# SBUF layout of the kernel: start offsets of the weight ring and of the turn-in phase's combination buffers

A Trainium2 kernel in raw Bass, reviewed for correctness before it was run.

## The reference

~~~python
import jax, jax.numpy as jnp
from jax import lax
import numpy as np
D_MODEL = 1024
BATCH = 1
SEQ = 512
DEPTH = 1
GLA_HEADS = 4
GLA_QK = D_MODEL // 2
GLA_V = D_MODEL
GLA_DK = GLA_QK // GLA_HEADS
GLA_DV = GLA_V // GLA_HEADS
GLA_LOWRANK = 16
GLA_LOGIT_NORM = 16.0
HGRN_EXPAND = 128
HGRN_HEADS = D_MODEL // HGRN_EXPAND
HGRN_K = D_MODEL
HGRN_V = D_MODEL
HGRN_DV = HGRN_V // HGRN_HEADS
D_FF = ((8 * D_MODEL // 3 + 255) // 256) * 256
CONV_W = 3
CHUNK = 64
EPS = 1e-6
IN_SIZES = (GLA_QK, GLA_QK, GLA_V, GLA_V, GLA_LOWRANK,
            HGRN_K, HGRN_K, HGRN_V, HGRN_V, D_MODEL, D_MODEL)
D_IN = sum(IN_SIZES)
kernel_name = "hybrid_gla_hgrn2_convffn_adaln"
def rmsnorm(x, w):
    x32 = x.astype(jnp.float32)
    return x32 * lax.rsqrt(jnp.mean(x32 * x32, axis=-1, keepdims=True) + EPS) * w.astype(jnp.float32)
def chunk_gated_linear_attn(q, k, v, log_g, scale):
    B, T, H, dk = q.shape
    dv = v.shape[-1]
    N = T // CHUNK
    def blk(t):
        return t.astype(jnp.float32).reshape(B, N, CHUNK, H, t.shape[-1]).transpose(0, 3, 1, 2, 4)
    q, k, v, log_g = blk(q) * scale, blk(k), blk(v), blk(log_g)
    b = jnp.cumsum(log_g, axis=3)
    b_ref = b[..., CHUNK // 2 - 1:CHUNK // 2, :]
    b_last = b[..., -1:, :]
    causal = jnp.tril(jnp.ones((CHUNK, CHUNK), dtype=bool))
    scores = jnp.einsum('bhnik,bhnjk->bhnij', q * jnp.exp(b - b_ref), k * jnp.exp(b_ref - b))
    scores = jnp.where(causal, scores, 0.0)
    o_intra = jnp.einsum('bhnij,bhnjv->bhniv', scores, v)
    chunk_state = jnp.einsum('bhnjk,bhnjv->bhnkv', k * jnp.exp(b_last - b), v)
    chunk_decay = jnp.exp(b_last[..., 0, :])
    def step(S, inp):
        d, u = inp
        return d[..., None] * S + u, S
    _, S_prev = lax.scan(step, jnp.zeros((B, H, dk, dv), jnp.float32),
                         (jnp.moveaxis(chunk_decay, 2, 0), jnp.moveaxis(chunk_state, 2, 0)))
    S_prev = jnp.moveaxis(S_prev, 0, 2)
    o_inter = jnp.einsum('bhnik,bhnkv->bhniv', q * jnp.exp(b), S_prev)
    return (o_intra + o_inter).transpose(0, 2, 3, 1, 4).reshape(B, T, H, dv)
def token_mixer(h, w_in, w_gk2, b_gk2, gla_norm_w, lb, hgrn_norm_w, w_out):
    B, T, _ = h.shape
    proj = h @ w_in
    idx = np.cumsum(np.array(IN_SIZES))[:-1].tolist()
    gq, gk, gv, gg, glr, hq, hf, hi, hg, ma, mb = jnp.split(proj, idx, axis=-1)
    def heads(t, n):
        return t.reshape(B, T, n, t.shape[-1] // n)
    log_alpha = jax.nn.log_sigmoid((glr @ w_gk2 + b_gk2).astype(jnp.float32)) / GLA_LOGIT_NORM
    o_a = chunk_gated_linear_attn(heads(gq, GLA_HEADS), heads(gk, GLA_HEADS), heads(gv, GLA_HEADS),
                                  heads(log_alpha, GLA_HEADS), GLA_DK ** -0.5)
    y_a = (rmsnorm(o_a, gla_norm_w) * jax.nn.silu(heads(gg, GLA_HEADS))).reshape(B, T, GLA_V)
    sf = jax.nn.sigmoid(hf.astype(jnp.float32))
    f = lb + (1.0 - lb) * sf
    key = (1.0 - lb) * jax.nn.sigmoid(-hf.astype(jnp.float32))
    o_b = chunk_gated_linear_attn(heads(jax.nn.silu(hq), HGRN_HEADS), heads(key, HGRN_HEADS),
                                  heads(hi, HGRN_HEADS), heads(jnp.log(f), HGRN_HEADS), HGRN_EXPAND ** -0.5)
    y_b = (rmsnorm(o_b, hgrn_norm_w) * jax.nn.silu(heads(hg, HGRN_HEADS))).reshape(B, T, HGRN_V)
    merged = jax.nn.sigmoid(ma) * y_a + jax.nn.sigmoid(mb) * y_b
    return merged @ w_out
def conv_ffn(h, w_up, conv_w, conv_b, w_down):
    u = h @ w_up
    u = lax.conv_general_dilated(u, conv_w[:, None, :].astype(u.dtype), window_strides=(1,),
                                 padding=[(CONV_W - 1, 0)],
                                 dimension_numbers=('NWC', 'WIO', 'NWC'),
                                 feature_group_count=2 * D_FF) + conv_b
    gate, up = jnp.split(u, 2, axis=-1)
    return (jax.nn.silu(gate) * up) @ w_down
def setup_inputs(seed: int = 0) -> dict:
    key = jax.random.key(seed)
    ks = jax.random.split(key, 20)
    def nrm(k, shape, scale):
        return jax.random.normal(k, shape, jnp.float32) * scale
    return {
        "x": nrm(ks[0], (BATCH, SEQ, D_MODEL), 1.0),
        "c": nrm(ks[1], (BATCH, D_MODEL), 1.0),
        "w_ada": nrm(ks[2], (DEPTH, D_MODEL, 6 * D_MODEL), 0.5 * D_MODEL ** -0.5),
        "b_ada": nrm(ks[3], (DEPTH, 6 * D_MODEL), 0.02),
        "norm_mix_w": 1.0 + nrm(ks[4], (DEPTH, D_MODEL), 0.02),
        "w_in": nrm(ks[5], (DEPTH, D_MODEL, D_IN), D_MODEL ** -0.5),
        "w_gk2": nrm(ks[6], (DEPTH, GLA_LOWRANK, GLA_QK), GLA_LOWRANK ** -0.5),
        "b_gk2": nrm(ks[7], (DEPTH, GLA_QK), 0.1),
        "gla_norm_w": 1.0 + nrm(ks[8], (DEPTH, GLA_DV), 0.02),
        "hgrn_lb": nrm(ks[9], (DEPTH + 1, HGRN_K), 0.1),
        "hgrn_norm_w": 1.0 + nrm(ks[10], (DEPTH, HGRN_DV), 0.02),
        "w_out": nrm(ks[11], (DEPTH, D_MODEL, D_MODEL), D_MODEL ** -0.5),
        "norm_ffn_w": 1.0 + nrm(ks[12], (DEPTH, D_MODEL), 0.02),
        "w_up": nrm(ks[13], (DEPTH, D_MODEL, 2 * D_FF), D_MODEL ** -0.5),
        "conv_w": nrm(ks[14], (DEPTH, CONV_W, 2 * D_FF), CONV_W ** -0.5),
        "conv_b": nrm(ks[15], (DEPTH, 2 * D_FF), 0.02),
        "w_down": nrm(ks[16], (DEPTH, D_FF, D_MODEL), D_FF ** -0.5),
        "final_norm_w": 1.0 + nrm(ks[17], (D_MODEL,), 0.02),
    }
def reference(x, c, w_ada, b_ada, norm_mix_w, w_in, w_gk2, b_gk2, gla_norm_w, hgrn_lb,
              hgrn_norm_w, w_out, norm_ffn_w, w_up, conv_w, conv_b, w_down, final_norm_w):
    out_dtype = x.dtype
    lb_all = jnp.cumsum(jax.nn.softmax(hgrn_lb.astype(jnp.float32), axis=0), axis=0)
    c_act = jax.nn.silu(c.astype(jnp.float32))
    h_res = x
    for l in range(DEPTH):
        ada = c_act @ w_ada[l] + b_ada[l]
        sh_a, sc_a, g_a, sh_f, sc_f, g_f = [t[:, None, :] for t in jnp.split(ada, 6, axis=-1)]
        h = rmsnorm(h_res, norm_mix_w[l]) * (1.0 + sc_a) + sh_a
        h_res = h_res + g_a * token_mixer(h, w_in[l], w_gk2[l], b_gk2[l], gla_norm_w[l],
                                          lb_all[l], hgrn_norm_w[l], w_out[l])
        h = rmsnorm(h_res, norm_ffn_w[l]) * (1.0 + sc_f) + sh_f
        h_res = h_res + g_f * conv_ffn(h, w_up[l], conv_w[l], conv_b[l], w_down[l])
    return rmsnorm(h_res, final_norm_w).astype(out_dtype)
_drawn_inputs = setup_inputs
def setup_inputs(seed=0):
    import zlib
    import numpy as np
    out = dict(_drawn_inputs(seed))
    spreads = {}
    factors = {'b_ada': 2.736,
     'norm_mix_w': 8.0,
     'w_gk2': 2.728,
     'b_gk2': 8.0,
     'gla_norm_w': 27.145,
     'hgrn_lb': 8.0,
     'hgrn_norm_w': 22.985,
     'norm_ffn_w': 22.748,
     'conv_b': 21.99,
     'final_norm_w': 8.503}
    for name, (base, spread) in spreads.items():
        noise = np.random.default_rng([zlib.crc32(name.encode()), seed]).standard_normal(out[name].shape)
        drawn = base * np.exp(spread * noise) if base else spread * noise
        out[name] = __import__('jax').numpy.asarray(drawn.astype(out[name].dtype))
    for name, factor in factors.items():
        out[name] = (out[name] * factor).astype(out[name].dtype)
    return out
~~~

## The kernel before

This version passed the check below.

Parts that the change does not touch are left out, as marked.

~~~python
from contextlib import ExitStack
import concourse.bass as bass
from concourse import mybir
F32 = mybir.dt.float32
F32R = mybir.dt.float32r
BF16 = mybir.dt.bfloat16
U32 = mybir.dt.uint32
ALU = mybir.AluOpType
ACT = mybir.ActivationFunctionType
P = 128
D = 1024
T = 512
KT = D // P
TT = T // P
CHUNK = 64
NCH = T // CHUNK
GROUPS = 4
D_FF = 2816
FT = D_FF // P
GLA_QK, GLA_V, LOWRANK = 512, 1024, 16
GLA_DV = GLA_V // GROUPS
HGRN_DV = 128
LOGIT_NORM = 16.0
SCALE2 = 1.0 / 128
EPS = 1e-6
GQ, GK, GV, GG = 0, GLA_QK, 2 * GLA_QK, 2 * GLA_QK + GLA_V
GLR = GG + GLA_V
HQ = GLR + LOWRANK
HF, HI, HG, MA, MB = (HQ + i * D for i in range(1, 6))
VALUES = [(GV, 256), (GV + P, 256), (HI, 256), (HI + P, 256)]
REST = [(HF, 256), (HF + P, 256), (GG, 256), (GG + P, 256), (MA, 256), (MA + P, 256),
        (HQ, 256), (HQ + P, 256), (HG, 256), (HG + P, 256), (MB, 256), (MB + P, 256)]
UNITS = [(GQ, P), (GK, P)] + VALUES + REST
NU = len(UNITS)
S_A, S_HQ, S_B = 8, 12, 14
RING, RAW = 6, 3
AHEAD = 4
PIECES = KT // 2
QUADS = [("A", 0), ("A", 1), ("A", 2), ("B", 0), ("B", 1), ("B", 2)]
PAIRS = len(QUADS) // 2
G11, GS1, GS2, GS4, GS3, G21, GA22 = range(7)
G_PASSES = ([(0, G11), (0, G21), (1, G11)] + [(0, p) for p in (GS1, GS2, GS4, GS3)] + [(1, G21), (0, GA22)]
            + [(1, p) for p in (GS1, GS2, GS4, GS3)] + [(2, G11), (1, GA22)]
            + [(2, p) for p in (GS1, GS2, GS4, GS3, G21, GA22)])
G_UNITS = [(q, p, i) for q, p in G_PASSES for i in range(2)]
NG = len(G_UNITS)
G_TILES = [(q, p, b) for q, p in G_PASSES if p in (GS4, GS3, G21, GA22) for b in range(2)]
NT = len(G_TILES)
G_STASHED = (G11, GS1, GS2)
G_SUM = 4
G_BLOCK = {G11: 0, GS1: 0, GS2: G_SUM, GA22: G_SUM, GS3: 1, GS4: 2, G21: 3}
G_PLACES = ((0, 2, 3, 1, 0), (4, 2, 3, 1, 0), (1, 2, 3, 0, 1))
G_FREED = {(1, 3): (0, G21), (1, 2): (0, GS4), (1, 1): (0, GS3), (2, 0): (1, G21), (2, 2): (1, GS4), (2, 1): (1, GS3),
           (2, 3): (1, GA22)}
G_X, G_Y, G_Z = ((6, 7), (4, 5), (6, 7)), (0, 1), (2, 3)
LEFT0 = 4
RUNS = ((0, 1, 6, 7, 12, 13), tuple(range(8)) + (12, 13), tuple(range(8)) + (12, 13), tuple(range(NU)))
EXEC = [(g, n) for g in range(GROUPS) for n in RUNS[g]]
SPLIT_AT = ({1: ((0, 6),), 6: ((0, 7), (1, 2)), 7: ((0, 12), (1, 3)), 12: ((0, 13), (1, 4)), 13: ((1, 0), (1, 1))},
            {0: ((1, 5),), 1: ((1, 6),), 2: ((1, 7),), 6: ((2, 2),), 7: ((1, 12), (2, 3)), 12: ((1, 13), (2, 4)),
             13: ((2, 0), (2, 1))},
            {0: ((2, 5),), 1: ((2, 6),), 2: ((2, 7),), 6: ((3, 2),), 7: ((2, 12), (3, 3)), 12: ((2, 13), (3, 4)),
             13: ((3, 0), (3, 1))},
            {0: ((3, 5),), 1: ((3, 6),), 2: ((3, 7),), 6: ((3, 8), (3, 9), (3, 10)), 7: ((3, 11),), 8: ((3, 12),),
             9: ((3, 13),), 12: ((3, 14), (3, 15), (3, 16)), 13: ((3, 17),), 14: ((4, 0),), 15: ((4, 1),)})
SPLITS = [(0, 0), (0, 1)] + [m for g in range(GROUPS) for n in RUNS[g] for m in SPLIT_AT[g].get(n, ())]
FIRST = PIECES + NG
U_OUT = FIRST + len(EXEC)
U_UP = U_OUT + KT
U_DOWN = U_UP + 2 * FT
assert U_OUT % RING == 0 and sorted(SPLITS[:-2]) == sorted(EXEC)
B_PROJ, B_MISC, B_STATE, B_O = 0, 2, 4, 6
V_BANKS = (0, 1, 4, 5)
OUT_BANKS = (0, 1, 4, 5)
LAST_BANKS = (5, 3)
SUM_BANK = 0
TAKE_AFTER = (1, 3)
MISC_Z = 2
MISC_T = (2, 2, 3)
MISC_S = (3, 3, 2)
O_B = (6, 7, 2, 3)
GROUP_STATES = 3 * (TT - 1)
CARRIED = (TT - 1) * P
EARLY, EARLIER = 3 * P, 2 * P
M_LO = (3, 3, 4, 4, 4, 4, 5, 6)
V_BADA, V_NMIX, V_NFFN, V_CONVB, V_LB, V_BGK = 0, 48, 56, 64, 108, 124
V_TAP0, V_TAP1, V_TAP2 = 128, 172, 256
SUMS_AFTER = {0: 1, 2: 2, 4: 3}
TURN_IN = {1: 1, 3: 2, 5: 3}
X_DVE = 2 * (TT - 1)
NP = FT // 2
COLS = D // 2
TOKS = T // 2
PASSES = ("11x11", "s1xt1", "s2xt2", "s4x22", "s3xt3", "12x21", "22xt4")
P11, PT1, PT2, P22, PT3, P21, PT4 = range(7)
WU = (NP + 1) // 2
DOWN = [(p, i) for p in (P11, PT1, PT2, P22, PT3, P21, PT4) for i in range(WU)]
ND = len(DOWN)
LAST = ND - 3
A_RANGES = ((0, 4), (4, 8), (8, NP))
A_RANGES_FIRST = ((2, 4), (4, 8), (8, NP))
A_SLOTS = 4
BANKS_X, BANKS_Y, BANKS_Z = (6, 7), (2, 3), (4, 5)
BANKS_OF = {P11: BANKS_X, PT1: BANKS_Y, PT2: BANKS_X, P22: BANKS_Y, PT3: BANKS_X, P21: BANKS_Z, PT4: BANKS_X}
OPENS = (P11, PT1, P21)
def pairs(i):
    return range(2 * i, min(2 * i + 2, NP))
def place(p, i):
    return DOWN.index((p, i))
def a_units():
    out = []
    for j, (p, i) in enumerate(DOWN):
        for q, (k0, k1) in enumerate(A_RANGES_FIRST if p == P11 else A_RANGES):
            if k0 // 2 == i:
                out.append((p, q, k0, k1, j, place(p, (k1 - 1) // 2)))
    return out
A_UNITS = a_units()
A_AT = {(p, k): m for m, (p, q, k0, k1, j0, j1) in enumerate(A_UNITS) for k in range(k0, k1)}
A_OF = {(p, q): m for m, (p, q, k0, k1, j0, j1) in enumerate(A_UNITS)}
FOLDS = ((P11, 0, 0, True), (PT1, 1, 1, False), (PT2, 0, 1, False), (P22, 0, 1, False), (PT3, 1, 1, False),
         (P21, 0, 0, True))
FOLD_AT = {place(p, WU - 1) + RING: n for n, (p, i, half, plus) in enumerate(FOLDS)}
WEIGHED = [(0, 1), (1, 1), (2, 1), (3, 1), (0, 0), (1, 0), (2, 0), (3, 0)]
def slot(u):
    return u % RING
def raw_slot(u):
    return (u - FIRST) % RAW
def raw_count(u):
    return (u - FIRST) // RAW + 1
def exec_of(g, n):
    return FIRST + EXEC.index((g, n))
def split_of(g, n):
    return FIRST + SPLITS.index((g, n))
def quad_of(n):
    for q in (2, S_A, S_B):
        if q <= n < q + 4:
            return q
    return None
def w_slot(g, n):
    if g == GROUPS:
        return n
    q = quad_of(n)
    return n % 2 if q is None else 2 + n - q
def g_slot(j):
    return (j + 4) % RING
def bank_of(g, n):
    return B_PROJ + exec_of(g, n) % 2
def slot_free(g, n):
    u = exec_of(g, n) if g < GROUPS else U_OUT
    if g < GROUPS and quad_of(n) is not None:
        u = exec_of(g, quad_of(n))
    for e in range(u - 1, FIRST - 1, -1):
        gg, m = EXEC[e - FIRST]
        q = quad_of(m)
        if q is not None and w_slot(g, n) >= 2 and m == q + 3 or q is None and w_slot(gg, m) == w_slot(g, n):
            return e + 1
    return PIECES + max(j for j in range(NG) if g_slot(j) == w_slot(g, n)) + 1
def act_count(g, n):
    i = EXEC.index((g, n))
    return TT + sum(not S_HQ <= m < S_B for _, m in EXEC[:i + 1])
def dve_count(g, n):
    i = EXEC.index((g, n))
    return sum(m >= S_A for _, m in EXEC[:i + 1])
def g_end(q, p):
    return 2 * G_PASSES.index((q, p)) + 1
def g_tile(q, p):
    return G_TILES.index((q, p, 0))
def g_stash(q, p):
    return 2 * [STASH_AT[j] for j in sorted(STASH_AT)].index((q, p))
def g_folds(q, p):
    return sum(pp != GA22 for _, pp, _ in G_TILES[:g_tile(q, p)]) + 2
def g_added(q):
    return 32 * (q + 1)
G_OUTS = (GS4, GS3, G21, GA22)
STASH_AT = {g_end(q, p) + RING + {(0, G11): 2, (1, G11): 6, (2, G11): 0}.get((q, p), -1): (q, p)
            for q, p in G_PASSES if p in G_STASHED}
FOLD_STEP = {g_end(q, p) + RING + {(0, G21): 2}.get((q, p), -(p == GS3)): (q, p) for q, p in G_PASSES if p in (GS4, GS3, G21)}
WEIGH_STEP = {g_end(q, p) + RING + {(0, G21): 4}.get((q, p), -(p == GS3)): (q, p) for q, p in G_PASSES if p in G_OUTS}
SIG_STEP = {j + 1: at for j, at in WEIGH_STEP.items()}
COMB_HI_STEP = {4: (0,), 6: (1,), 8: (2, 3)}
COMB_LO_STEP = {4: 0, 7: 1, 8: 2, 9: 3}
FIRST_SUM_STEP = {4: 0, 17: 1, 29: 2}
SUM_STEP = {2: (0, 1), 6: (2,), 8: (3,)}
assert len(STASH_AT) == 3 * PAIRS and len(FOLD_STEP) == 3 * PAIRS and len(WEIGH_STEP) == 4 * PAIRS
ADA_STEPS = {0: (7, 7), 1: (1, 2, 3, 3, 4, 4, 5, 6, 6), 2: (1, 2, 3, 3, 4, 4, 5, 6, 6),
             3: (1, 2, 3, 3, 4, 4, 5, 6, 8, 9, 10, 11)}
ADA_AT = [(g, n) for g in range(GROUPS) for n in ADA_STEPS[g]]
assert len(ADA_AT) == GROUPS * KT
def ada_rows_at(g, n):
    return [r for r, at in enumerate(ADA_AT) if at == (g, n)]
def build(nc, x, c, w_ada, b_ada, norm_mix_w, w_in, w_gk2, b_gk2, gla_norm_w, hgrn_lb, hgrn_norm_w,
          w_out, norm_ffn_w, w_up, conv_w, conv_b, w_down, final_norm_w, out):
    ctx = ExitStack()
    with ctx:
        def sem(name):
            return ctx.enter_context(nc.semaphore(name))
        def sbuf(stack):
            def alloc(name, shape, dt=F32):
                return stack.enter_context(nc.sbuf_tensor(name, shape, dt))
            return alloc
        sb = sbuf(ctx)
        raw = sb("raw", [P, RAW, KT, P])
        w_hi = sb("w_hi", [P, RING, KT, P], F32R)
        w_lo = sb("w_lo", [P, RING, KT, P], F32R)
        h_hi = sb("h_hi", [P, KT, T], F32R)
        h_lo = sb("h_lo", [P, KT, T], F32R)
        vecs = sb("vecs", [P, 3 * P])
        ada = sb("ada", [P, 48])
        ident = sb("ident", [P, P])
        ones = sb("ones", [P, P])
        cols = sb("cols", [P, 64])
        eps_c, one_c = cols[:, 0:1], cols[:, 1:2]
        c_act = cols[:, 2:10]
        a_mix = cols[:, 10:18]
        lb, omlb = cols[:, 18:26], cols[:, 26:34]
        a_ffn = cols[:, 34:42]
        ssq, rst = cols[:, 45:49], cols[:, 49:53]
        decay2 = cols[:, 42:54].rearrange("p (h t) -> p h t", t=TT)
        qscale = cols[:, 58:59]
        frs = cols[:, 54:58]
        fss = sb("fss", [P, 2 * TT])
        lbt = sb("lbt", [P, 5, KT])
        lrT = sb("lrT", [P, T])
        gk2 = sb("gk2", [P, T])
        gk2_g = sb("gk2_g", [P, P])
        scan_mask = sb("scan_mask", [P, T], BF16)
        causal = sb("causal", [P, P])
        init = ExitStack()
        si = sbuf(init)
        xT = si("xT", [P, KT, T])
        x_tok = si("x_tok", [P, TT, D])
        w_first = si("w_first", [P, KT, 4, P])
        rows = si("rows", [P, 3, P])
        c_row = si("c_row", [KT, P])
        c_rep = si("c_rep", [P, KT, 32])
        w_lr = si("w_lr", [P, KT, 32])
        xs = si("xs", [P, 2, T])
        ada_w0 = si("ada_w0", [P, 2, KT, 2, 2 * P])
        ada_row = si("ada_row", [P, P])
        init_gap = si("init_gap", [P, 2 * P])
        h_full = si("h_full", [P, KT, T])
        init.close()
        mix = ExitStack()
        sm = sbuf(mix)
        merged = sm("merged", [P, KT, T])
        qs = sm("qs", [P, 2, T])
        ks = sm("ks", [P, 2, T])
        qe = sm("qe", [P, 2, T])
        kp = sm("kp", [P, 2, T])
        gate = sm("gate", [P, 2 * TT, 2 * P])
        sg = sm("sg", [P, 2, T])
        lg = sm("lg", [P, 2, T])
        v = sm("v", [P, TT, 4 * P])
        bcum = sm("bcum", [P, 2, T])
        d_ref = sm("d_ref", [P, 2, T])
        d_last = sm("d_last", [P, 2, T])
        key = sm("key", [P, 2, T])
        qry = sm("qry", [P, 2, T])
        kT = sm("kT", [P, 2, TT, P])
        sT = sm("sT", [P, 2, TT, P])
        kx = sm("kx", [P, 2, TT, CHUNK])
        qx = sm("qx", [P, 2, TT, CHUNK])
        gnw_b = sm("gnw_b", [P, 2 * P])
        hnw_b = sm("hnw_b", [P, P])
        state = sm("state", [P, TT - 1, 2 * P])
        ada_w = sm("ada_w", [P, 2, D])
        ada_acc = sm("ada_acc", [P, D])
        decay = sm("decay", [P, 3, NCH])
        rms = sm("rms", [P, 3 * TT])
        rn = sm("rn", [P, 3 * TT])
        stack = sm("stack", [P, 32])
        ada_t = sm("ada_t", [P, GROUPS, 32])
        squares = d_ref[:, 0]
        mix.close()
        turn_in = ExitStack()
        sg_ = sbuf(turn_in)
        g_merged = sg_("g_merged", [P, KT, T])
        g_blocks = sg_("g_blocks", [P, 4, 2, T])
        g_gate = sg_("g_gate", [P, 2 * TT, 2 * P])
        g_sg = sg_("g_sg", [P, 2, T])
        g_block4 = sg_("g_block4", [P, 2, T])
        g_v = sg_("g_v", [P, TT, 4 * P])
        comb_hi = sg_("comb_hi", [P, 4, 4, 2 * P], F32R)
        comb_lo = sg_("comb_lo", [P, 4, 4, 2 * P], F32R)
        g_norms = sg_("g_norms", [P, 3 * P])
        stash = sg_("stash", [P, 3, 2, T])
        turn_in.close()
        sf = sbuf(ctx)
        prod = sf("prod", [P, FT, T])
        hres = sf("hres", [P, KT, T])
        hres_tok = sf("hres_tok", [P, TT, D])
        conv = sf("conv", [P, 6, T])
        n_tmp = sf("n_tmp", [P, 2, T])
        rn2 = sf("rn2", [P, T])
        fw_b = sf("fw_b", [P, D])
        p0_hi = sf("p0_hi", [P, T], F32R)
        p0_lo = sf("p0_lo", [P, T], F32R)
        gf_b = sf("gf_b", [P, D])
        gf_dram = nc.dram_tensor("gf_dram", [D], F32, kind="Internal").ap()
        xT_dram = nc.dram_tensor("xT_saved_dram", [P, KT, T], F32, kind="Internal").ap()
        ps = ctx.enter_context(nc.psum_tensor("ps", [P, 8, T], F32))
        rows_zero = sem("rows_zero")
        rows_in = sem("rows_in")
        load_in = [sem(f"load_in{i}") for i in range(TT + PIECES)]
        x_in, w_first_in, block_in = load_in[:TT], load_in[TT:], load_in
        gk2_in = sem("gk2_in")
        fw_in = sem("fw_in")
        c_in = sem("c_in")
        w_lr_in = sem("w_lr_in")
        ada0_in = [sem(f"ada0_in{i}") for i in range(PIECES)]
        ada_in = [sem(f"ada_in{i}") for i in range(2)]
        raw_in = [sem(f"raw_in{i}") for i in range(RAW)]
        xT_out = sem("xT_out")
        xT_back = sem("xT_back")
        out_done = sem("out_done")
        const_made = sem("const_made")
        cols_made = sem("cols_made")
        mask_made = sem("mask_made")
        vecs_turned = sem("vecs_turned")
        vecs_made = sem("vecs_made")
        start_act = sem("start_act")
        start_dve = sem("start_dve")
        x_turned = sem("x_turned")
        xT_made_act = sem("xT_made_act")
        xT_made_dve = sem("xT_made_dve")
        rdiag_made = sem("rdiag_made")
        rb_done = sem("rb_done")
        c_turned = sem("c_turned")
        c_rep_made = sem("c_rep_made")
        xs_made = sem("xs_made")
        w_lr_zero = sem("w_lr_zero")
        gk2_zero = sem("gk2_zero")
        lr_done = sem("lr_done")
        lr_taken = sem("lr_taken")
        ada0_summed = sem("ada0_summed")
        ada0_row_made = sem("ada0_row_made")
        ada0_turned = sem("ada0_turned")
        ada0_made = sem("ada0_made")
        stack_made = sem("stack_made")
        ada_folded = sem("ada_folded")
        ada_summed = sem("ada_summed")
        h_full_made = sem("h_full_made")
        h_hi_made = sem("h_hi_made")
        h_lo_made = sem("h_lo_made")
        hi_made = sem("hi_made")
        lo_made = sem("lo_made")
        proj_done = sem("proj_done")
        taken_act = sem("taken_act")
        taken_dve = sem("taken_dve")
        ada_used = sem("ada_used")
        ada_made = sem("ada_made")
        gk2_made = sem("gk2_made")
        a_made = sem("a_made")
        t_made = sem("t_made")
        stashed = sem("stashed")
        folded = sem("folded")
        side_sig = sem("side_sig")
        side_weighed = sem("side_weighed")
        z_done = sem("z_done")
        z_made = sem("z_made")
        soft_step = sem("soft_step")
        ln_made = sem("ln_made")
        sig_made = sem("sig_made")
        la_made = sem("la_made")
        scan_made = sem("scan_made")
        d_made = sem("d_made")
        exp_made = sem("exp_made")
        kd_made = sem("kd_made")
        qd_made = sem("qd_made")
        kk_made = sem("kk_made")
        qq_made = sem("qq_made")
        turned = sem("turned")
        kT_made = sem("kT_made")
        scored = sem("scored")
        sT_made = sem("sT_made")
        u_done = sem("u_done")
        state_made = sem("state_made")
        o_done = sem("o_done")
        sq_made = sem("sq_made")
        rn_made = sem("rn_made")
        nw_in = sem("nw_in")
        nw_made = sem("nw_made")
        sides_made = sem("sides_made")
        gated = sem("gated")
        rms_made = sem("rms_made")
        y_made = sem("y_made")
        summed = sem("summed")
        mt_done = sem("mt_done")
        merged_made = sem("merged_made")
        m_hi_made = sem("m_hi_made")
        m_lo_made = sem("m_lo_made")
        hres_made = sem("hres_made")
        sq2_made = sem("sq2_made")
        sq2_summed = sem("sq2_summed")
        ss2_done = sem("ss2_done")
        last_half_done = sem("last_half_done")
        last_half_made = sem("last_half_made")
        last_half_squared = sem("last_half_squared")
        ss2_half_done = sem("ss2_half_done")
        ha_made = sem("ha_made")
        rn2_step = sem("rn2_step")
        a_ffn_made = sem("a_ffn_made")
        n_made = sem("n_made")
        n_hi_made = sem("n_hi_made")
        n_lo_made = sem("n_lo_made")
        gf_saved = sem("gf_saved")
        gf_in = sem("gf_in")
        ht_done = sem("ht_done")
        ht_made = sem("ht_made")
        conv_a = sem("conv_a")
        conv_b_ = sem("conv_b_")
        conv_made = sem("conv_made")
        gate_made = sem("gate_made")
        t_in = sem("t_in")
        r22_in = sem("r22_in")
        r21_in = [sem(f"r21_in{i}") for i in range(RAW)]
        t_added = [sem(f"t_added{i}") for i in range(WU)]
        r_added = [sem(f"r_added{i}") for i in range(RAW)]
        s1_made = sem("s1_made")
        s2_made = sem("s2_made")
        s3_made = sem("s3_made")
        s4_made = sem("s4_made")
        p_first_hi = sem("p_first_hi")
        p_first_lo = sem("p_first_lo")
        root_made = sem("root_made")
        prod_made = sem("prod_made")
        p_hi_made = sem("p_hi_made")
        p_lo_made = sem("p_lo_made")
        y_done = sem("y_done")
        fin_step = sem("fin_step")
        fsq_made = sem("fsq_made")
        frs_made = sem("frs_made")
        fin_weighed = sem("fin_weighed")
        fin_made = sem("fin_made")
        fin_last_act = sem("fin_last_act")
        fin_last_dve = sem("fin_last_dve")
        def unit_view(w):
            return w[0].rearrange("(k p) c -> p k c", p=P)
        win_v, wout_v, wup_v, wada_v = map(unit_view, (w_in, w_out, w_up, w_ada))
        wdown_v = w_down[0].rearrange("(f p) n -> f p n", p=P)
        def prod_wait(eng, g, n):
            e = EXEC.index((g, n))
            if e < 2:
                eng.wait_ge(folded, g_folds(PAIRS - 1, GS4))
                return
            gg, m = EXEC[e - 2]
            if m < S_A:
                eng.wait_ge(taken_act, act_count(gg, m))
            else:
                eng.wait_ge(taken_dve, dve_count(gg, m))
        def quad_cols(kind, g):
            return [c + 2 * P * g for c in ((GG, MA) if kind == "A" else (HG, MB))]
        def side_a(g, t):
            return merged[:, 2 * g + t // 2, (t % 2) * 2 * P:(t % 2 + 1) * 2 * P]
        def side_b(g, t):
            return side_a(GROUPS - 1, t) if g == 2 else gate[:, (g % 2) * TT + t]
        def g_dest(x):
            q, p, b = G_TILES[x]
            kind, g = QUADS[2 * q + (p in (GS4, GS3))]
            t = b + 2 * (p in (GS3, GA22))
            return kind, (side_a if kind == "A" else side_b)(g, t)
        def g_sides(p, b):
            return sg[:, b] if p == GA22 else stash[:, (G21, GS3, GS4).index(p), b]
        def block_at(q, k, i):
            at = G_PLACES[q][k]
            if at == 0:
                return raw[:, i].rearrange("p k c -> p (k c)").rearrange("p (a b) -> p a b", b=T)
            if at == 1:
                return (raw[:, 2] if i == 0 else g_blocks[:, 0].rearrange("p a b -> p (a b)").rearrange("p (k c) -> p k c", c=P)
                        ).rearrange("p k c -> p (k c)").rearrange("p (a b) -> p a b", b=T)
            if at == 2:
                return g_blocks[:, 1 + i]
            if at == 4:
                return gate[:, 4 * i:4 * i + 4].rearrange("p a b -> p (a b)").rearrange("p (a b) -> p a b", b=T)
            return g_blocks[:, 3] if i == 0 else g_block4[:]
        def block_count(q, k, i):
            at = G_PLACES[q][k]
            if at == 4:
                return ada0_in[i], 32 + 32
            s_ = 2 * at + i
            return load_in[s_], (16 if s_ < TT else 32) + 32 * sum(at in G_PLACES[qq][:4] for qq in range(q + 1))
        def block_src(q, k, i, half):
            kind, g = QUADS[2 * q + (1 if k in (1, 2) else 0)]
# ... lines 484 to 2255 left out
_INS = ["x", "c", "w_ada", "b_ada", "norm_mix_w", "w_in", "w_gk2", "b_gk2", "gla_norm_w", "hgrn_lb",
        "hgrn_norm_w", "w_out", "norm_ffn_w", "w_up", "conv_w", "conv_b", "w_down", "final_norm_w"]
def kernel(**inputs):
# ... lines 2259 to 2263 left out
    for name in _INS:
        a = np.ascontiguousarray(inputs[name])
        arrays[f"in_{name}_dram"] = a
        args.append(nc.dram_tensor(f"in_{name}_dram", a.shape, mybir.dt.from_np(a.dtype), kind="ExternalInput").ap())
    out = nc.dram_tensor("out_dram", (1, T, D), F32, kind="ExternalOutput").ap()
# ... lines 2269 to 2272 left out
~~~

## The change

The change adds two 384-byte-per-partition spacers. `row_start` goes ahead of `raw`, and so ahead of every persistent tensor and every phase overlay. `comb_start` goes ahead of `comb_hi` and `comb_lo` in the turn-in overlay. Together they move the start addresses of the weight rings and of the TensorE operands made for the turn-in passes, without touching any instruction, wait or count.

~~~diff
--- before.py
+++ after.py
@@ -198,8 +198,9 @@
             def alloc(name, shape, dt=F32):
                 return stack.enter_context(nc.sbuf_tensor(name, shape, dt))
             return alloc
         sb = sbuf(ctx)
+        row_start = sb("row_start", [P, 96])
         raw = sb("raw", [P, RAW, KT, P])
         w_hi = sb("w_hi", [P, RING, KT, P], F32R)
         w_lo = sb("w_lo", [P, RING, KT, P], F32R)
         h_hi = sb("h_hi", [P, KT, T], F32R)
@@ -279,8 +280,9 @@
         g_gate = sg_("g_gate", [P, 2 * TT, 2 * P])
         g_sg = sg_("g_sg", [P, 2, T])
         g_block4 = sg_("g_block4", [P, 2, T])
         g_v = sg_("g_v", [P, TT, 4 * P])
+        comb_start = sg_("comb_start", [P, 96])
         comb_hi = sg_("comb_hi", [P, 4, 4, 2 * P], F32R)
         comb_lo = sg_("comb_lo", [P, 4, 4, 2 * P], F32R)
         g_norms = sg_("g_norms", [P, 3 * P])
         stash = sg_("stash", [P, 3, 2, T])
~~~

## The check

The check is the build for the chip, then a run in the instruction-level simulator with its race detector on. The run must end, and the outputs must be finite and agree with the reference within bounds. The ways it can end:

A. it passes
B. a data race: two accesses to the same memory (SBUF, PSUM or DRAM) that nothing orders, a PSUM bank conflict among them
C. a semaphore race: a wait that different increments can meet, or an increment or clear that is not ordered with a wait and can change what the wait sees
D. deadlock or hang: instructions wait on each other for ever, whether the build finds the cycle, the simulator stops, or the run times out
E. NaN or inf turns up in an output or on the way
F. wrong values: finite, but they differ from the reference by more than the check allows
G. a read of memory that was never written or still holds another tile's data, or an access out of bounds
H. the build refuses the kernel: no space, an operand or instruction that the hardware rules do not allow, or a check of the builder such as low-precision accumulation
I. the chip stops the program with an error

## The review, before the run

No instruction, semaphore or PSUM bank changes, so only addresses can break. `init`, `mix`, `turn_in` and the final set are overlays: each stack is closed after allocation and the next reuses the same bytes. Below are byte offsets per partition, measured from the end of the persistent tensors.

**Space.** The persistent tensors take 103552 bytes and become 103936. The largest overlay is the final one: `prod` 45056, `hres` and `hres_tok` 32768, `conv` 12288, `n_tmp` 4096, `rn2` 2048, `fw_b` 4096, `p0_hi` and `p0_lo` 4096, `gf_b` 4096, in all 108544. The new total is 212480. The Trainium skill's page "SBUF — State Buffer" gives about 208 KiB usable (212992), so it fits with about 500 bytes left. That is tight, but a small reserve at the base still fits.

**`row_start`.** It moves every overlay by the same amount, so all aliases between overlays are kept. Element alignment holds because 384 is a multiple of 4. Safe.

**`comb_start`.** It moves only the tail of `turn_in` against the other overlays.
- Before: `comb_hi` 57344–73728, `comb_lo` 73728–90112, `g_norms` 90112–91648, `stash` 91648–103936.
- After: `comb_hi` 57728–74112, `comb_lo` 74112–90496, `g_norms` 90496–92032, `stash` 92032–104320.
- In `mix`, summing `merged` through `qx` gives 90112. `gnw_b` is therefore 90112–91136 and `hnw_b` 91136–91648.

The old `g_norms` (`[P, 3 * P]`, 1536 bytes) covered exactly `gnw_b` plus `hnw_b`. In `init`, `ada_row` plus `init_gap` fill the same 1536 bytes, so `h_full` starts just past them. Both look like reservations that let the norm weights be loaded (`nw_in`, `nw_made`) while `h_full`, the combinations and the stash are live. `WEIGH_STEP` and `side_weighed` suggest why: the gate sides are weighed by the norm weights during the turn-in passes.

After the change the reservation has moved away and `comb_lo` covers 90112–90496. That is `comb_lo[:, 3, 3, 160:256]` on top of `gnw_b[:, 0:96]`.

**Ordering of that overlap.** `COMB_LO_STEP = {4: 0, 7: 1, 8: 2, 9: 3}` writes index 3 at step 9. The first weighing is (0, G21): `g_end` is 3, plus RING 6, plus 4, so step 13. The norm-weight DMA has to land before then. In the old layout its only visible predecessor on these bytes is `ada_row`, so it can be issued early.

The writer of `comb_lo` had no reason to wait for `nw_in`, and the DMA had no reason to wait for the combination or for TensorE's reads of it. TensorE reads `comb_lo` over all three quad pairs, while `nw_made` and the weighing touch the same bytes. Unordered accesses from DMA, elementwise engines and TensorE are the likely first report.

If some chain happens to order them all, the bytes still hold another tensor's data. Either 96 of 256 GLA norm weights become tiny residuals, or the residual operand holds weights.

**Other moved aliases.**
- `stash` against `mix`: slot 0 still meets `state` and `ada_w[:, 0]`; slot 1 meets both halves of `ada_w`; slot 2 meets `ada_w[:, 1]` and `ada_acc`. These pairs are unchanged.
- `stash` against `h_full`: slot 0 now also reaches the first 96 tokens of k=2. The first stash is at step 9, beside the last combination, so a wait counted per slot might no longer cover it.
- `comb_hi` now reaches the first 384 bytes of `qry`. Writes there probably wait for the end of the turn-in passes.
- `g_merged`, `g_blocks`, `g_gate`, `g_sg`, `g_block4` and `g_v` precede the spacer and are unmoved.

The alias of `comb_lo` on `gnw_b` deserves the least trust. The omitted code could order all of it, which would turn the failure from a race into one of another kind.

A 4%, B 70%, C 1%, D 1%, E 2%, F 17%, G 2%, H 3%, I 0%.

Forecast: B

## The result

The version failed with a data race.

~~~text
RaceCondition: Single-core race (core 0)
WRITE(comb_lo) without proper synchronization with prior op WRITE(gnw_b) that updates nw_in to 16, but this WRITE only waited on nw_in >= 0. The prior op is SDMA packets on HWDGE queue of SP (qSPDynamicHW) engines 0,1,2,3,4,5,6,7,8,9,10,11,12,13,14,15 (#41 on engine 0).
Prior Instruction I-99 :  SP DMACopy out=[dt.float32@gnw_b_set:[[256, 128], [1, 256]]] in=[dt.float32@in_gla_norm_w_dram_set:[[0, 128], [1, 256]]] queue=qSPDynamicHW mode=Copy oob_is_err=True cce_op=AluOpType.bypass single_packet=False ant_dge_precooked=True  update:S[nw_in]+=16
Current Instruction I-2558 : DVE TensorTensor wait:S[p_hi_made]>=4 out=[dt.float32r@comb_lo_set+3072:[[4096, 128], [1, 1024]]] in=[dt.float32@h_full_set+2304:[[4096, 128], [512, 4], [1, 256]], dt.float32@comb_hi_set+3072:[[4096, 128], [1, 1024]]] op=AluOpType.subtract  update:S[p_lo_made]++1
~~~

## The repair

A later version passed the same check. Against the failing version:

~~~diff
--- before.py
+++ after.py
@@ -275,19 +275,18 @@
         mix.close()
         turn_in = ExitStack()
         sg_ = sbuf(turn_in)
         g_merged = sg_("g_merged", [P, KT, T])
         g_blocks = sg_("g_blocks", [P, 4, 2, T])
         g_gate = sg_("g_gate", [P, 2 * TT, 2 * P])
         g_sg = sg_("g_sg", [P, 2, T])
         g_block4 = sg_("g_block4", [P, 2, T])
         g_v = sg_("g_v", [P, TT, 4 * P])
-        comb_start = sg_("comb_start", [P, 96])
         comb_hi = sg_("comb_hi", [P, 4, 4, 2 * P], F32R)
         comb_lo = sg_("comb_lo", [P, 4, 4, 2 * P], F32R)
         g_norms = sg_("g_norms", [P, 3 * P])
         stash = sg_("stash", [P, 3, 2, T])
         turn_in.close()
         sf = sbuf(ctx)
         prod = sf("prod", [P, FT, T])
         hres = sf("hres", [P, KT, T])
         hres_tok = sf("hres_tok", [P, TT, D])
~~~

## Why

**Cause.** The faulty line is `comb_start = sg_("comb_start", [P, 96])`. The overlays `init`, `mix` and `turn_in` start at the same address, because each stack is closed before the next one allocates. A spacer inside one overlay therefore moves its later tensors against all the others.

Offsets below are bytes per partition from the start of the overlays.

- In `mix`, `merged` through `qx` sum to 90112. `gnw_b` is 90112–91136 and `hnw_b` is 91136–91648.
- In `turn_in` before the change, `comb_lo` is 73728–90112 and `g_norms` is 90112–91648. `g_norms` therefore covered exactly the 1536 bytes of `gnw_b` and `hnw_b`.
- In `init`, `ada_w0` ends at 90112. `ada_row` (512 bytes) and `init_gap` (1024 bytes) fill the same 1536 bytes, and `h_full` starts at 91648.

All three layouts thus kept `comb_lo` and `h_full` off the norm weights. The spacer adds 384 bytes ahead of `comb_hi`. `comb_lo` then ends at 90496 and `g_norms` begins there, so 90112–90496 belongs to both `comb_lo` and `gnw_b`.

**The message.** The earlier access is the SP DMA that fills `gnw_b`, 256 floats on 128 partitions, and adds 16 to `nw_in`. The later access is a DVE subtract into `comb_lo_set+3072` with 1024 elements. That is `comb_lo[:, 3]`, bytes 86400–90496 after the change. Its last 96 floats, `comb_lo[:, 3, 3, 160:256]`, lie on `gnw_b[:, 0:96]`.

The subtract shows the wait `S[p_hi_made]>=4`, which matches the fourth `comb_hi` slice that it subtracts. The detector finds that it "only waited on nw_in >= 0", so nothing on the DVE's side requires the DMA to have landed. In the old layout no such wait was needed, because the two tensors shared no byte.

**Repair.** One line goes: `comb_start`. `comb_hi`, `comb_lo`, `g_norms` and `stash` return to their old offsets within the overlay, and `g_norms` again covers exactly the norm weights. This removes the overlap itself, so it is a cure rather than a silenced check.

A wait on `nw_in` before the subtract (not run) would order this pair but leave both tensors on the same 384 bytes. The subtract would then replace 96 norm weights with residuals, which is a fault of its own unless their last reader had already finished.

**Unrelated lines.** `row_start` stays, and the repaired version passes. It precedes all the overlays and moves them by the same amount, so no alias changes. It also shows that the build accepts a total of 212480 bytes: 103936 persistent plus 108544 for the final set.

**Not settled.** The printed report names one pair. The spacer also put the start of `qry` under `comb_hi` and moved `stash` 384 bytes against `h_full`. Whether either would have raised a report of its own is not shown. The run also does not show what the outputs would have been.

## On a chip

It would very probably do harm: a DMA and the DVE write the same 384 bytes per partition with no wait between them, so either 96 GLA norm weights are replaced by small residuals or residuals that TensorE uses are replaced by norm weights. This rests on the offsets computed from the code, and on the Trainium skill's page "DMA: Bandwidth & Descriptors", which makes the completion semaphore the sign that a DMA's data has landed. How late the norm weights are read is not shown, so the exact damage is open.

## The review in hindsight

The review forecast B and named the pair. What decided it was summing both overlays in bytes. That gave "`comb_lo[:, 3, 3, 160:256]` on top of `gnw_b[:, 0:96]`", and the tool's `comb_lo_set+3072` with 1024 elements ends on exactly those floats.

The second step was to read `g_norms`, and `ada_row` plus `init_gap`, as reservations for the norm weights. From this followed "The writer of `comb_lo` had no reason to wait for `nw_in`", which is nearly the wording of the report.

It cleared `row_start` because a spacer ahead of every overlay keeps all aliases, and the repaired version keeps that line and passes. The space count also held. No real flaw affects the verdict. It listed DMA, elementwise engines and TensorE together as parties to the race, where the first report was the narrower pair of DMA and DVE.

## What to carry to other kernels

When tensors are laid out as overlays of the same bytes, a spacer ahead of all overlays is harmless to their aliases, but a spacer inside one overlay moves its tail against every other. After such a change, add up the byte offsets of each overlay and list which tensors newly share bytes. Treat a tensor that seems only to take up room, as `g_norms` and `init_gap` do here, as a possible reservation for data that an early DMA loads. A new overlap comes with no wait made for it, since the old layout needed none. Here restoring the layout removed the fault, while an added wait would have ordered the two writes and left the bytes shared.
